# A change to a kernel

A Trainium2 kernel in raw Bass. Each change is traced through the code before it is run; then its result is given, and at the end why.

## The inputs

From the reference program:

~~~python
D_MODEL = 2048
BATCH = 1
SEQ = 256
DEPTH = 1
CHUNK = 64
EPS = 1e-6
A_HEADS = 8
A_DK = 128
A_DV = 128
A_CONV = 4
A_QK = A_HEADS * A_DK
A_V = A_HEADS * A_DV
B_HEADS = 4
B_DK = 128
B_DV = 256
B_GATE_RANK = 16
B_GATE_NORM = 16.0
B_QK = B_HEADS * B_DK
B_V = B_HEADS * B_DV
N_GROUPS = 4
EXP_PER_GROUP = 8
N_EXPERTS = N_GROUPS * EXP_PER_GROUP
TOPK_IN_GROUP = 2
D_FF_EXPERT = 512
ROW_BLOCK = 128
IN_SPLITS = (A_QK, A_QK, A_V, A_V, A_HEADS, A_HEADS,
             B_QK, B_QK, B_V, B_V, B_GATE_RANK, D_MODEL, D_MODEL)
IN_COLS = 2 * A_QK + 2 * A_V + 2 * A_HEADS + 2 * B_QK + 2 * B_V + B_GATE_RANK + 2 * D_MODEL
kernel_name = "hybrid_gdn_gla_hiermoe_block"
_drawn_inputs = setup_inputs
def setup_inputs(seed: int = 0) -> dict:
    key = jax.random.key(seed)
    ks = jax.random.split(key, 24)
    L, D = DEPTH, D_MODEL
    nrm = jax.random.normal
    dt = jnp.exp(jax.random.uniform(ks[4], (L, A_HEADS)) * (jnp.log(0.1) - jnp.log(0.001)) + jnp.log(0.001))
    return {
        "x": nrm(ks[0], (BATCH, SEQ, D), jnp.float32),
        "norm_mix": 1.0 + 0.01 * nrm(ks[1], (L, D)),
        "w_in": nrm(ks[2], (L, D, IN_COLS)) * D ** -0.5,
        "conv_a": nrm(ks[3], (L, A_CONV, 2 * A_QK + A_V)) * A_CONV ** -0.5,
        "a_log": jnp.log(jax.random.uniform(ks[5], (L, A_HEADS), minval=1.0, maxval=16.0)),
        "dt_bias": dt + jnp.log(-jnp.expm1(-dt)),
        "a_norm": 1.0 + 0.01 * nrm(ks[6], (L, A_DV)),
        "w_gk2": nrm(ks[7], (L, B_GATE_RANK, B_QK)) * B_GATE_RANK ** -0.5,
        "b_gk": 0.1 * nrm(ks[8], (L, B_QK)),
        "b_norm": 1.0 + 0.01 * nrm(ks[9], (L, B_DV)),
        "w_oa": nrm(ks[10], (L, A_V, D)) * A_V ** -0.5,
        "w_ob": nrm(ks[11], (L, B_V, D)) * B_V ** -0.5,
        "w_out": nrm(ks[12], (L, D, D)) * D ** -0.5,
        "norm_ffn": 1.0 + 0.01 * nrm(ks[13], (L, D)),
        "w_rg": nrm(ks[14], (L, D, N_GROUPS)) * D ** -0.5,
        "b_rg": 0.01 * nrm(ks[15], (L, N_GROUPS)),
        "w_re": nrm(ks[16], (L, D, N_GROUPS, EXP_PER_GROUP)) * D ** -0.5,
        "b_re": 0.01 * nrm(ks[17], (L, N_GROUPS, EXP_PER_GROUP)),
        "w1": nrm(ks[18], (L, N_EXPERTS, D, D_FF_EXPERT)) * D ** -0.5,
        "w3": nrm(ks[19], (L, N_EXPERTS, D, D_FF_EXPERT)) * D ** -0.5,
        "w2": nrm(ks[20], (L, N_EXPERTS, D_FF_EXPERT, D)) * D_FF_EXPERT ** -0.5,
        "norm_final": 1.0 + 0.01 * nrm(ks[21], (D,)),
    }
def setup_inputs(seed=0):
    import zlib
    import numpy as np
    out = dict(_drawn_inputs(seed))
    spreads = {}
    factors = {'norm_mix': 3.005,
     'a_norm': 8.0,
     'b_norm': 4.419,
     'norm_ffn': 3.853,
     'b_rg': 64.0,
     'b_re': 39.336,
     'norm_final': 30.522}
    for name, (base, spread) in spreads.items():
        noise = np.random.default_rng([zlib.crc32(name.encode()), seed]).standard_normal(out[name].shape)
        drawn = base * np.exp(spread * noise) if base else spread * noise
        out[name] = __import__('jax').numpy.asarray(drawn.astype(out[name].dtype))
    for name, factor in factors.items():
        out[name] = (out[name] * factor).astype(out[name].dtype)
    return out
~~~

## The kernel

This version passes the check below. Parts that the changes do not touch are left out, as marked.

~~~python
from contextlib import ExitStack
import concourse.bass as bass
from concourse import mybir
F32 = mybir.dt.float32
F32R = mybir.dt.float32r
I32 = mybir.dt.int32
ALU = mybir.AluOpType
ACT = mybir.ActivationFunctionType
AX = mybir.AxisListType
P = 128
D = 2048
SEQ = 256
NM = SEQ // P
KT = D // P
CB = 512
# ... lines 16 to 18 left out
CT = 4
CHUNK = CT * CB
HALF = D // 2
BCH = KT // CT
EPS = 1e-6
A_HEADS, A_D, TAPS = 8, 128, 4
B_HEADS, B_DK, B_DV, RANK = 4, 128, 256, 16
GATE_NORM = 16.0
GH = 4
# ... lines 28 to 34 left out
C_BQ = C_BETA + 2 * A_HEADS
# ... lines 36 to 41 left out
NSM = 2 * A_HEADS + RANK
# ... lines 43 to 52 left out
BLOCKS = ([("gla", i, C_BQ + CB * i) for i in (2, 3, 0, 1, 4, 5)]
# ... lines 54 to 58 left out
def by_channel(b):
    which, i, _ = BLOCKS[b]
# ... lines 61 to 65 left out
RING_A = 4
NSPLIT = 3
# ... lines 68 to 73 left out
GLA_STEPS = (["rbc", "small", "cw", "smallT", "blrT", "gc", "gkT", "lv_eye"]
             + [f"lv{b}" for b in LEVELS] + ["kd", "bS", "bo0", "bo1", "obT0", "obT1"])
GDN_STEPS = (["gcb", "ktok", "A", "PT", "vtok", "ssq", "Y1"]
             + [f"{w}{b}" for b in LEVELS[1:] for w in ("Tt", "Y", "dU") if b > 2 or w != "Tt"]
             + ["u0", "wT", "S", "v1", "oi", "o", "oaT"])
# ... lines 79 to 84 stand in the diff
     "lv4": 2, "lv8": 1, "lv16": 2, "lv32": 1, "lv64": 2, "kd": 1, "bo1": 3},
] + [
    {f"{k}.0": v for k, v in
     {"gcb": 9, "PT": 2, "ssq": 2, "dU2": 1, "dU4": 1, "dU8": 1, "dU16": 1, "dU32": 1,
# ... lines 89 to 93 left out
def fillers():
# ... lines 95 to 102 left out
    assert q == len(BLOCKS) * BCH
    return out
FILL = fillers()
def build(nc, x, norm_mix, w_in, conv_a, a_log, dt_bias, a_norm, w_gk2, b_gk, b_norm, w_oa, w_ob, w_out,
# ... lines 107 to 113 stand in the diff
    w1_v = w1[0].rearrange("e (p k) f -> e p (k f)", k=KT)
    w3_v = w3[0].rearrange("e (p k) f -> e p (k f)", k=KT)
    w2_v = w2[0].rearrange("e (p t) n -> e p (t n)", t=FT)
    w2_h = w2[0].rearrange("e (p t) n -> e p t n", t=FT)
    with ExitStack() as ctx:
        semaphores = {}
        def sem(name):
            if name not in semaphores:
                semaphores[name] = ctx.enter_context(nc.semaphore(name))
            return semaphores[name]
        FREE = 53200
        ARENA = nc.sbuf_base + (-nc.sbuf_base) % 32
        arena = ctx.enter_context(nc.sbuf_tensor("arena", [P, FREE], F32))
# ... lines 127 to 129 left out
        def split_tensor(name, at, size):
# ... lines 131 to 133 left out
        hTh = split_tensor("hT_hi", H0, KT * SEQ).rearrange("p (k t) -> p k t", k=KT)
        H1 = H0 + KT * SEQ
        hTl = split_tensor("hT_lo", H1, KT * SEQ).rearrange("p (k t) -> p k t", k=KT)
        OAB = H1 + KT * SEQ
# ... lines 138 to 140 left out
        obT = obT_f.rearrange("p (k t) -> p k t", k=A_HEADS)
        RM = at
        MIX = 6 * NM * CB + 12840 + 4 * NM * CB
        RA = RM + MIX
        ringA, at = cut(RA, RING_A * CHUNK)
        ringA = ringA.rearrange("p (s n) -> p s n", s=RING_A)
        w_hi, w_lo = [], []
# ... lines 148 to 157 left out
        x1 = arena[:, OAB:OAB + NM * D].rearrange("p (m d) -> p m d", m=NM)
        at = consts
        ident, at = cut(at, P)
# ... lines 161 to 170 left out
        zs, at = cut(at, NM * NSM)
        nmix, at = cut(at, KT)
# ... lines 173 to 179 left out
        beta, at = cut(at, half16)
# ... lines 181 to 192 left out
        ssqk, at = cut(at, 16)
# ... lines 194 to 202 left out
        nfft, at = cut(at, KT)
        ssp, at = cut(at, NM * NC)
# ... lines 205 to 210 stand in the diff
        zs3 = zs.rearrange("p (m c) -> p m c", m=NM)
        def mh(t):
            return t.rearrange("p (m h) -> p m h", m=NM)
# ... lines 214 to 217 left out
        LAST = RM + MIX - 4 * NM * CB
        Z0, _ = cut(LAST, 4 * NM * CB)
        xs0 = Z0.rearrange("p (m d) -> p m d", m=NM)
# ... lines 221 to 236 left out
        T_ = names
        def zsl(which, i):
# ... lines 239 to 242 left out
            base = {"gla": Z1, "gdn0": Z0, "gdn1": Z1}[which]
# ... lines 244 to 253 left out
        h2, _ = cut(H1, NM * D)
# ... lines 255 to 296 left out
        def bank(i, n=CB):
            return psum[:, i * CB:i * CB + n]
        def pair(step):
            return psum[:, (4 + 2 * (STEPS.index(step) % 2)) * CB:(4 + 2 * (STEPS.index(step) % 2)) * CB + 2 * CB]
        def drained(step):
            base, _, g = step.partition(".")
            g = int(g or 0)
            if base[0] == "Y" and base != "Y1":
                return "Y", 2 * (g * 6 + LEVELS.index(int(base[1:])))
            if base in ("Y1",) or base[:2] == "dU":
                return "U", g * 7 + (1 if base == "Y1" else LEVELS.index(int(base[2:])) + 1)
            if base[:2] == "Tt":
# ... lines 309 to 321 stand in the diff
            return f"pair{i % 2}_full", i // 2 + 1
        def wait(eng, what):
            eng.wait_ge(sem(what[0]), what[1])
        U3 = "p (u t) -> p u t"
        HP = P // 2
# ... lines 327 to 349 left out
        class Splitter:
            def __init__(self, split, evacuate, lag=0):
                self.x, self.blocks, self.split, self.evacuate, self.lag = 0, 0, split, evacuate, lag
            def follow(self, end):
                while self.x < end:
                    if self.x + NSPLIT < CHUNKS:
                        self.split(self.x + NSPLIT)
                    self.x += 1
                    self.evacuate_to(self.x - self.lag)
            def evacuate_to(self, end):
                while self.blocks < min(end, CH_MIX) // BCH:
                    self.evacuate(self.blocks)
                    self.blocks += 1
            def before(self, step, most=CHUNKS):
                i = STEPS.index(step)
                end, last = chunks_before(i), chunks_before(i - 1) if i else 0
                self.seen = end
                self.follow(min(end - min(1, end - last), self.x + most))
                if most == CHUNKS:
                    self.evacuate_to(end)
            def rest(self):
# ... lines 371 to 391 stand in the diff
                if c >= PRE:
                    for h in range(BCH):
                        load(x, win_v[:, h * CT:(h + 1) * CT, C_MB + c * CB:C_MB + (c + 1) * CB])
                        x += 1
                for v in (woa_v, wob_v):
                    for h in range(A_HEADS // CT):
                        load(x, v[:, h * CT:(h + 1) * CT, c * CB:(c + 1) * CB])
                        x += 1
            for c in range(NC):
# ... lines 401 to 407 stand in the diff
            assert x == CHUNKS
            def load_pair(pair, n, u, lo, hi):
                for j in range(lo, hi):
                    part, e = divmod(j, 2)
                    v, q = ((w1_v, w3_v, w2_v)[part // 2], part % 2)
                    slot = (PER_PAIR * u + j) % RING_M
                    sp.wait_ge(sem("slotM_free"), n * PER_PAIR + (PER_PAIR * u + j + 1))
# ... lines 415 to 422 left out
            wait(sp, ("mT", NC))
            load_quarters(0, EARLY_SLOTS)
            wait(sp, ("chunk", CHUNKS))
            load_quarters(EARLY_SLOTS, RING_M - 1)
            wait(sp, ("ss2", 1))
            wait(sp, ("logits", NC))
# ... lines 429 to 431 left out
            wait(sp, ("rounds_ready", 1))
# ... lines 433 to 441 left out
            def last_slot(j, piece):
                slot = (PER_PAIR + j) % RING_M
                if piece == 0:
                    sp.wait_ge(sem("slotM_free"),
                               more_rounds * (PAIRS * PER_PAIR) + ((PAIRS - 1) * PER_PAIR + j + 1))
                return ringM[slot], f"slotM{slot // 2}"
            for piece in range(2):
                for e in range(2):
                    slot, name = last_slot(RING_M - 2 + e, piece)
                    sp.dma_start(slot[:, piece * D:(piece + 1) * D],
                                 w3_v[2 * (PAIRS - 1) + e, :, (2 + piece) * D:(3 + piece) * D])\
                        .then_inc(sem("part_in" if piece else name), 16)
            for half in range(2):
                for piece, (t0, t1) in enumerate(((0, 2), (2, 4)) if half == 0 else ((0, 2), (2, 3), (3, 4))):
                    for e in range(2):
                        slot, name = last_slot(RING_M + 2 * half + e, piece)
                        sp.dma_start(slot[:, t0 * HALF:t1 * HALF].rearrange("p (t n) -> p t n", t=t1 - t0),
                                     w2_h[2 * (PAIRS - 1) + e, :, t0:t1, half * HALF:(half + 1) * HALF])\
                            .then_inc(sem(f"w2_tail{half + piece - 1}" if piece else name), 16)
            sp.wait_ge(sem("slotM_free"), more_rounds * (PAIRS * PER_PAIR) + (PAIRS * PER_PAIR + RING_M - 4))
            sp.dma_start(nfin, norm_final.partition_broadcast(P)).then_inc(sem("nfin_in"), 16)
            for m in range(NM):
                for h, name in enumerate(("y_lo", "y_hi")):
                    wait(sp, (name, m + 1))
# ... lines 466 to 469 left out
        def _(pool):
# ... lines 471 to 480 left out
                                    pattern=[[-1, P]], channel_multiplier=1).then_inc(sem("ident"), 1)
            link(nc.gpsimd.affine_select(out=upT, in_=upT, compare_op=ALU.is_ge, fill=0.0, base=0,
                                         pattern=[[1, P]], channel_multiplier=-1))
            def masks(upper):
# ... lines 485 to 487 left out
                for part in range(2):
                    for b in LEVELS:
                        mb = P // (2 * b)
                        if upper:
                            base, st = ((-1000, [[-2 * b, mb], [1000, 2], [0, b]]) if part == 0
                                        else (b - 1, [[2 * b, mb], [0, 2], [0, b]]))
                        else:
                            base, st = ((-b, [[-2 * b, mb], [-1000, 2], [0, b]]) if part == 0
# ... lines 496 to 508 left out
            def small(dst, src, name):
# ... lines 510 to 539 left out
            for g in range(NG):
# ... lines 541 to 550 left out
                nc.gpsimd.tensor_tensor(rqk[:, 8:16], ssqk[:, 8:16], pw[:, 8:16], ALU.pow).then_inc(sem("rqk"), 1)
# ... lines 552 to 574 left out
                wait(pool, ("ssqk", g + 1))
# ... lines 576 to 578 left out
                link(nc.gpsimd.tensor_tensor(rms[:, 0:8], rms[:, 0:8], rqk[:, 0:8], ALU.mult))
                link(nc.gpsimd.tensor_tensor(rms[:, 0:8], rms[:, 0:8], rqk[:, 0:8], ALU.mult))
# ... lines 581 to 587 stand in the diff
            small(nfft, norm_ffn[0].rearrange("(k p) -> p k", k=KT), "wr_in")
            pool.wait_ge(sem("wr_in"), 48)
            nc.gpsimd.tensor_tensor(wr, wr, nfft.unsqueeze(2).to_broadcast([P, KT, GROUPS + NE]), ALU.mult)\
# ... lines 591 to 624 left out
            for k in range(2):
                cs = slice(k * CB, (k + 1) * CB)
# ... lines 627 to 635 left out
        def _(act):
            def high(x):
                act.wait_ge(sem(f"raw{x % RING_A}"), 16 * (x // RING_A + 1))
                if x >= NSPLIT:
                    act.wait_ge(sem("chunk"), x - NSPLIT + 1)
                nc.scalar.activation(w_hi[x % NSPLIT], ringA[:, x % RING_A, :], ACT.Copy).then_inc(sem("w_hi"), 1)
            def evac(b):
                if by_channel(b):
                    return
                which, i, _ = BLOCKS[b]
                act.wait_ge(sem("chunk"), BCH * (b + 1))
# ... lines 647 to 651 left out
                for m in range(NM):
                    if which in ("gateA", "gateB"):
                        j = nc.scalar.activation(dst[:, m, :], bank(2 * (b % 2) + m), ACT.Tanh,
                                                 scale=rstdh[:, m:m + 1])
                    else:
                        j = nc.scalar.activation(dst[:, m, :], bank(2 * (b % 2) + m), ACT.Copy,
                                                 scale=rstd[:, m:m + 1])
                j.then_inc(sem("z"), 1)
            def result(step):
                sp_.before(step)
                wait(act, full(step))
# ... lines 663 to 708 stand in the diff
            nc.scalar.activation(alog, alog, ACT.Exp)
            act.wait_ge(sem("softplus_a"), 1)
            nc.scalar.activation(na, na, ACT.Ln, bias=1.0).then_inc(sem("softplus_a"), 1)
            sp_.before("gc")
            wait(act, ("gate_cols", 2))
# ... lines 714 to 721 left out
            for i, b in enumerate(LEVELS):
# ... lines 723 to 727 left out
                nc.scalar.activation(T_["bE"], T_["bE"], ACT.Exp, scale=1.0 / GATE_NORM).then_inc(sem("bE"), 1)
                if i:
                    sp_.before(f"lv{LEVELS[i - 1]}")
            sp_.before("lv64")
# ... lines 732 to 747 stand in the diff
            for g in range(NG):
                s = f".{g}"
# ... lines 750 to 758 left out
                for i in CONV_ORDER:
                    wait(act, evicted(6 + 4 * g + i))
                    for h in range(GH):
                        j = nc.scalar.activation(T_[f"zT{i}"].rearrange("p (h t) -> p h t", h=GH)[:, h, :],
                                                 c[i].rearrange("p (h t) -> p h t", h=GH)[:, h, :], ACT.Copy,
                                                 scale=cwv[:, i, g * GH + h, TAPS - 1:TAPS])
                    j.then_inc(sem("tap0"), 1)
                for at, i in enumerate(CONV_ORDER):
                    sp_.before("ktok" + s, most=2 if at else 3)
                    act.wait_ge(sem("conv"), 3 * g + at + 1)
                    nc.scalar.activation(c[i], T_[f"zT{i}"], ACT.Tanh, scale=0.5).then_inc(sem("tconv"), 1)
                wait(act, ("Dn", g + 1))
                nc.scalar.activation(T_["Dm"], T_["Dm"], ACT.Exp, scale=-1.0).then_inc(sem("expD"), 1)
# ... lines 772 to 776 left out
                nc.scalar.activation(T_["zT0"], pair("ktok" + s), ACT.Copy).then_inc(sem("ktok"), 1)
# ... lines 778 to 792 left out
                nc.scalar.activation(T_["T"][:, 0:512], pair("u0" + s)[:, 0:512], ACT.Copy).then_inc(sem("u0"), 1)
# ... lines 794 to 796 left out
                wait(act, full("S" + s))
                nc.scalar.activation(T_["aS"], pair("S" + s)[:, 0:512], ACT.Copy).then_inc(sem("a_S"), 1)
                wait(act, full("v1" + s))
                nc.scalar.activation(T_["T"][:, 512:1024], pair("v1" + s)[:, 0:512], ACT.Copy).then_inc(sem("v1"), 1)
                nc.scalar.activation(T_["L1"], Zb[:, 3 * 1024:4 * 1024], ACT.Tanh, scale=0.5).then_inc(sem("tz"), 1)
                sp_.before("o" + s)
                wait(act, ("a_o", g + 1))
# ... lines 804 to 817 left out
                    act.wait_ge(sem("chunk"), a_at)
# ... lines 819 to 831 left out
                    act.wait_ge(sem("x1"), 2 * c + m + 1)
# ... lines 833 to 917 left out
        def _(dve):
# ... lines 919 to 925 left out
            stt = nc.vector.scalar_tensor_tensor
            def low(x):
                dve.wait_ge(sem("w_hi"), x + 1)
                tt(w_lo[x % RING_A], ringA[:, x % RING_A, :], w_hi[x % NSPLIT].bitcast(F32), ALU.subtract)\
                    .then_inc(sem("w_lo"), 1)
            def result(step):
                sp_.before(step)
                wait(dve, full(step))
# ... lines 934 to 951 stand in the diff
                which, i, _ = BLOCKS[b]
                dve.wait_ge(sem("chunk"), BCH * (b + 1))
                if which == "gdn1" and i == 0:
                    wait(dve, ("obT", 2))
                dst, scale = zsl(which, i), rbc
                if which == "gla":
                    dve.wait_ge(sem("rbc"), 1)
                    wait(dve, full("cw"))
                    dst, scale = (T_["bqT"], rbcq) if i == 0 else (T_["bkT"], rbc)
                banks = psum[:, 2 * (b % 2) * CB:(2 * (b % 2) + 2) * CB]
# ... lines 962 to 973 stand in the diff
            wait(dve, ("ident", 1))
            wait(dve, ("rstd", 1))
            for m in range(NM):
                i = ts(rdiag[:, m * P:(m + 1) * P], ident, rstd[:, m:m + 1], None, ALU.mult)
            i.then_inc(sem("rdiag"), 1)
            sp_.follow(FIRST_BLOCKS * BCH)
            result("rbc")
            nc.vector.tensor_copy(rbc, pair("rbc")[:, 0:SEQ])
            ts(rbcq, pair("rbc")[:, 0:SEQ], QSCALE, None, ALU.mult).then_inc(sem("rbc"), 1)
# ... lines 983 to 992 stand in the diff
            wait(dve, ("softplus_a", 2))
            link(stt(xa, xa, 0.0, na, ALU.max, ALU.add))
            link(tt(mh(xa), mh(xa), alog.unsqueeze(1).to_broadcast([P, NM, A_HEADS]), ALU.mult))
            ts(gdec, xa, -1.0, None, ALU.mult).then_inc(sem("gdec"), 1)
            result("gc")
            link(nc.vector.tensor_copy(gcol, pair("gc")[:, 0:half16]))
            tt(gdif, pair("gc")[:, half16:2 * half16], gcol, ALU.subtract).then_inc(sem("gate_cols"), 1)
# ... lines 1000 to 1004 left out
            tt(b4, pair("gkT").rearrange("p (h t) -> p h t", h=B_HEADS),
               bgk.unsqueeze(2).to_broadcast([P, B_HEADS, SEQ]), ALU.add).then_inc(sem("gkx"), 1)
            dve.wait_ge(sem("gkx"), 1)
            stt(T_["bE"], T_["bT"], -1.0, T_["bT"], ALU.mult, ALU.min).then_inc(sem("gkn"), 1)
# ... lines 1009 to 1038 left out
            for i, b in enumerate(LEVELS):
# ... lines 1040 to 1048 left out
                tt(eup, bup, ref, ALU.subtract).then_inc(sem("bdist"), 1)
# ... lines 1050 to 1067 left out
            result("lv64")
            q4 = qm.rearrange("p (h n t) -> p h n t", h=B_HEADS, n=NM)
# ... lines 1070 to 1076 stand in the diff
            dve.wait_ge(sem("b_sq"), 1)
            nc.vector.reduce_sum(rms[:, 0:4], T_["bqT"].rearrange("p (h e) -> p h e", h=B_HEADS), axis=AX.X)
# ... lines 1079 to 1089 left out
            for i in range(2):
                if i:
                    wait(dve, full(f"obT{i}"))
# ... lines 1093 to 1098 left out
                j.then_inc(sem("obT"), 1)
            for g in range(NG):
# ... lines 1101 to 1128 left out
                for at, w in enumerate(CONV_ORDER):
                    dve.wait_ge(sem("tconv"), 3 * g + at + 1)
                    stt(c[w], c[w], 1.0, T_[f"zT{w}"], ALU.add, ALU.mult).then_inc(sem("silu"), 1)
# ... lines 1132 to 1163 left out
                ts(ssqk[:, 0:8], pair("ssq" + s)[:, 0:8], 4 * EPS, None, ALU.add).then_inc(sem("ssqk"), 1)
# ... lines 1165 to 1194 left out
                   mh(eg)[:, 1, hs_g].unsqueeze(2).to_broadcast([P, GH, P]), ALU.mult).then_inc(sem("inter"), 1)
                wait(dve, full("o" + s))
                nc.vector.tensor_copy(u4(T_["Y"])[:, :, 0, :], u4(pair("o" + s))[:, :, 0, :])
                dve.wait_ge(sem("inter"), g + 1)
                tt(u4(T_["Y"])[:, :, 1, :], u4(pair("o" + s))[:, :, 1, :], units(T_["inter"], GH), ALU.add)\
                    .then_inc(sem("a_o"), 1)
# ... lines 1201 to 1216 left out
            for i, o in enumerate((oaT_f, obT_f)):
                dve.wait_ge(sem("o_hi"), i + 1)
                tt(o_lo[i], o, o_hi[i].bitcast(F32), ALU.subtract).then_inc(sem("o_lo"), 1)
            def low_columns(j):
                c = MERGE[j][0]
                dve.wait_ge(sem("mTh"), j + 1)
                stt(hTl[:, CT * c:CT * (c + 1), :].rearrange("p k t -> p (k t)"), psum[:, 6 * CB:8 * CB], 0.5,
                    hTh[:, CT * c:CT * (c + 1), :].rearrange("p k t -> p (k t)").bitcast(F32), ALU.mult,
                    ALU.subtract).then_inc(sem("mT"), 1)
            for j, (c, a_at, b_at, end) in enumerate(MERGE):
                cs = slice(c * CB, (c + 1) * CB)
# ... lines 1228 to 1230 left out
                dve.wait_ge(sem("chunk"), b_at)
# ... lines 1232 to 1235 left out
                dve.wait_ge(sem("chunk"), end)
# ... lines 1237 to 1246 left out
                tt(gateA[:, :, cs], gateA[:, :, cs], tyb, ALU.add).then_inc(sem("merged"), 1)
# ... lines 1248 to 1252 left out
            for c in range(NC):
                cs = slice(c * CB, (c + 1) * CB)
                sp_.follow(CH_MERGE + BCH * (c + 1))
                for m in range(NM):
                    if c == NC - 1 and m == 0:
                        wait(dve, ("first_part", 1))
# ... lines 1259 to 1265 stand in the diff
            nc.vector.memset(above[:, :, 0, EPG:EPG + 1], 0.0)
# ... lines 1267 to 1303 left out
            tt(m_(rt["d"]), lg, gm, ALU.subtract).then_inc(sem("r_diff"), 1)
# ... lines 1305 to 1320 left out
            tt(rt["dm"], rt["m2"], rt["m1"], ALU.subtract).then_inc(sem("r_diff"), 1)
# ... lines 1322 to 1407 left out
        def _(pe):
            mm, tr = nc.tensor.matmul, nc.tensor.transpose
# ... lines 1410 to 1415 left out
            def chunk(x, m_banks, lhs, k0, start, stop, rows0=False):
                pe.wait_ge(sem("w_lo"), x + 1)
                wh, wl = w_hi[x % NSPLIT], w_lo[x % RING_A]
                for m in range(NM):
                    for k in range(CT):
                        cs, ms = slice(k * CB, (k + 1) * CB), slice(m * P, (m + 1) * P)
# ... lines 1422 to 1427 left out
                i.then_inc(sem("chunk"), 1)
            def chunk_by_channel(x, b, h):
                pe.wait_ge(sem("w_lo"), x + 1)
                wh, wl = w_hi[x % NSPLIT], w_lo[x % RING_A]
                banks = psum[:, 2 * (b % 2) * CB:(2 * (b % 2) + 2) * CB]
                for k in range(CT):
                    for head in range(GH):
                        o = banks[:, head * SEQ:(head + 1) * SEQ]
                        cs = slice(k * CB + head * P, k * CB + (head + 1) * P)
# ... lines 1437 to 1441 left out
                i.then_inc(sem("chunk"), 1)
# ... lines 1443 to 1451 left out
                    project(x)
            def keep_running(times):
# ... lines 1454 to 1480 stand in the diff
            wait(pe, ("rdiag", 1))
            done("rbc", mm(pair("rbc")[:, 0:SEQ], ones, rdiag, start=True, stop=True))
# ... lines 1483 to 1491 left out
            fill("small")
            open_pair("cw")
            pe.wait_ge(sem("small_in"), SMALL)
            for j in range(3 * A_HEADS):
# ... lines 1496 to 1509 stand in the diff
            fill("blrT")
            open_pair("gc")
            pe.wait_ge(sem("pool_setup"), 1)
            wait(pe, ("gdec", 1))
            mm(pair("gc")[:, 0:half16], upT, gdec, start=True, stop=True)
            done("gc", mm(pair("gc")[:, half16:2 * half16], ones, gdec, start=True, stop=True))
# ... lines 1516 to 1522 stand in the diff
            done("gkT", i)
            fill("gkT")
            open_pair("lv_eye")
            wait(pe, evicted(3))
            for u in range(GU):
                sl = slice(u * P, (u + 1) * P)
                for r in range(2):
                    part = slice(u * P + r * HP, u * P + (r + 1) * HP)
# ... lines 1531 to 1534 left out
            for j, b in enumerate(LEVELS):
# ... lines 1536 to 1538 left out
                for u in range(GU):
# ... lines 1540 to 1543 left out
                    else:
                        for r in range(2):
                            part = slice(u * P + r * HP, u * P + (r + 1) * HP)
# ... lines 1547 to 1551 left out
            for h in range(B_HEADS):
                i = tr(pair("kd")[:, h * P:(h + 1) * P], T_["kdT"][:, h * P:(h + 1) * P], ident)
            done("kd", i)
            fill("kd")
# ... lines 1556 to 1562 stand in the diff
                       start=True, stop=True)
            done("bS", i)
            fill("bS")
            wait(pe, ("attn", len(LEVELS)))
            for n in range(NM):
# ... lines 1568 to 1574 stand in the diff
                    o = pair(st)[:, h * B_DV:(h + 1) * B_DV]
                    i = mm(o, T_["attn"][:, sl], vrow(n, h), start=True, stop=(n == 0))
                    if n:
                        i = mm(o, qm[:, sl], T_["bS"][:, h * B_DV:(h + 1) * B_DV], start=False, stop=True)
# ... lines 1579 to 1739 left out
                        pe.wait_ge(sem("x1"), 2 * c + m + 1)
# ... lines 1741 to 1745 left out
                pe.wait_ge(sem("x1"), 2 * (c + 1))
# ... lines 1747 to 1763 left out
                    pe.wait_ge(sem("x1"), 2 * (c - 1))
# ... lines 1765 to 1821 left out
            def last_down(n, u, arrived):
                def combine(k):
                    pe.wait_ge(sem("ylo"), n * NC + (k + 1))
                    for m in range(NM):
# ... lines 1826 to 1828 left out
                        ms = slice(m * P, (m + 1) * P)
                        mm(bank(j % 4), comb[u][:, ms], y_hi[k], start=True, stop=False)
                        mm(bank(j % 4), comb[u][:, ms], y_lo[k], start=False, stop=True).then_inc(sem("cmb"), 1)
                for piece in range(4):
                    half, tp = divmod(piece, 2)
                    if tp:
                        wait(pe, (f"w2_tail{half}", 32))
# ... lines 1836 to 1853 left out
            def expert_pair(n, it, u, more, first=False):
# ... lines 1855 to 1860 left out
                for w in range(2):
# ... lines 1862 to 1865 left out
                    for q in range(4):
# ... lines 1867 to 1871 left out
                                gather(n, q + 1, first=True)
                        if q % 2 == 0:
                            src = arrived(4 * w + q)
                        elif w and q == 3 and not more:
                            wait(pe, ("part_in", 48))
                        for k in range(CT * q, CT * q + CT):
                            for e in range(2):
                                if first:
                                    rows = src[q % 2][:, (e * CT + k % CT) * CB:(e * CT + k % CT + 1) * CB]
# ... lines 1881 to 1915 left out
                for k in range(NC):
# ... lines 1917 to 1920 left out
                    for m in range(NM):
                        if k >= 2:
                            pe.wait_ge(sem("xadd"), n * 8 + (8 + 2 * (k - 2) + m + 1))
                        ms = slice(m * P, (m + 1) * P)
# ... lines 1925 to 1957 left out
~~~

## The check

Each version is built for the chip and then run in the instruction-level simulator with its race detector on. The run must end, and the outputs must be finite and agree with the reference within bounds. A version can fail by a data race, a semaphore race, a deadlock, NaN or inf, wrong values, a read of memory that it has not written, or a refusal by the build. The simulator fills memory that was never written with NaN and refuses most reads of bytes that still belong to an earlier tile.

## Change 1, to the kernel above

~~~diff
--- before.py
+++ after.py
@@ -79,6 +79,7 @@
 STEPS = GLA_STEPS + [f"{s}.{g}" for g in range(NG) for s in GDN_STEPS]
 CONV_ORDER = (1, 0, 2)
 FIRST_BLOCKS = 2
+HALVED = 2
 SPAN_BLOCKS = [7, 4 + PRE, 1 + NC]
 SPANS = [
     {"small": 1, "smallT": 0, "cw": 1, "blrT": 2, "gc": 1, "gkT": 6, "lv_eye": 2, "lv1": 2, "lv2": 1,
@@ -107,7 +108,7 @@
           norm_ffn, w_rg, b_rg, w_re, b_re, w1, w3, w2, norm_final, y):
     x_v = x[0].rearrange("(m p) d -> p m d", p=P)
     y_v = y[0].rearrange("(m p) d -> p m d", p=P)
-    win_v = w_in[0].rearrange("(p k) n -> p k n", k=KT)
+    win_v = w_in[0].rearrange("(k p) n -> p k n", p=P)
     wout_v = w_out[0].rearrange("(k p) n -> p k n", p=P)
     woa_v = w_oa[0].rearrange("(k p) n -> p k n", p=P)
     wob_v = w_ob[0].rearrange("(k p) n -> p k n", p=P)
@@ -205,6 +206,7 @@
         bias, at = cut(at, GROUPS + NE)
         rbc, at = cut(at, SEQ)
         rbcq, at = cut(at, SEQ)
+        nmix_row = rbcq[0:KT, 0:P]
         rdiag, at = cut(at, NM * P)
         brg, bre = bias[:, 0:GROUPS], bias[:, GROUPS:GROUPS + NE]
         assert at <= FREE, at
@@ -309,13 +311,14 @@
                 return "T", g * 6 + LEVELS.index(int(base[2:]))
             if base[:2] == "lv":
                 return "attn_tmp", (1 if base == "lv_eye" else LEVELS.index(int(base[2:])) + 2)
-            alias = {"small": "small_t", "smallT": "zs", "o": "a_o", "bo0": "b_o", "bo1": "b_o", "obT0": "obT", "obT1": "obT",
-                     "ssq": "ssqk", "S": "a_S", "kd": "kdtok", "gc": "gate_cols", "oi": "inter", "gkT": "gkx"}
+            alias = {"small": "small_out", "smallT": "small_out", "blrT": "small_out", "o": "a_o", "kd": "gla_out",
+                     "bS": "gla_out", "bo0": "gla_out", "bo1": "gla_out", "obT0": "obT", "obT1": "obT", "ssq": "ssqk",
+                     "S": "a_S", "gc": "gate_cols", "oi": "inter", "gkT": "gkx"}
             if base == "ktok":
                 return "ktok", 2 * g + 2
             if base == "A":
                 return "A", 2 * g + 1
-            n = {"bo1": 2, "obT1": 2, "gc": 2}.get(base, 1)
+            n = {"smallT": 2, "blrT": 4, "bS": 2, "bo0": 4, "bo1": 5, "obT1": 2, "gc": 2}.get(base, 1)
             return alias.get(base, base), g + n
         def full(step):
             i = STEPS.index(step)
@@ -371,21 +374,30 @@
                 self.follow(self.seen)
         @block.sync
         def _(sp):
-            sp.dma_start(xs0[:, 0, :], x_v[:, 0, :]).then_inc(sem("x_in0"), 16)
-            sp.dma_start(nmix, norm_mix[0].rearrange("(p k) -> p k", k=KT)).then_inc(sem("nmix_in"), 16)
-            sp.dma_start(xs0[:, 1, :], x_v[:, 1, :]).then_inc(sem("x_in1"), 16)
             def load(x, src):
                 if x >= RING_A:
                     sp.wait_ge(sem("chunk"), x - RING_A + 1)
                 sp.dma_start(ringA[:, x % RING_A, :].rearrange("p (k n) -> p k n", k=CT), src)\
                     .then_inc(sem(f"raw{x % RING_A}"), 16)
-            _, _, c = BLOCKS[0]
-            for h, name in enumerate(("part_in", "raw0")):
-                sp.dma_start(ringA[:, 0, h * 2 * CB:(h + 1) * 2 * CB].rearrange("p (k n) -> p k n", k=2),
-                             win_v[:, 2 * h:2 * h + 2, c:c + CB]).then_inc(sem(name), 16)
-            x = 1
+            def load_half(x, half):
+                c, k = BLOCKS[0][2], x * CT + 2 * half
+                sp.dma_start(ringA[:, x, half * 2 * CB:(half + 1) * 2 * CB].rearrange("p (k n) -> p k n", k=2),
+                             win_v[:, k:k + 2, c:c + CB]).then_inc(sem(f"raw{x}" if half else f"half{x}"), 16)
+            def load_tokens(q):
+                cs = slice(q * CB, (q + 1) * CB)
+                sp.dma_start(xs0[:, :, cs], x_v[:, :, cs]).then_inc(sem(f"x_in{q}"), 16)
+            load_half(0, 0)
+            load_tokens(0)
+            load_half(0, 1)
+            load_tokens(1)
+            load_half(1, 0)
+            load_half(1, 1)
+            load_tokens(2)
+            x = HALVED
             for b, (_, _, c) in enumerate(BLOCKS):
-                for h in range(1 if b == 0 else 0, BCH):
+                for h in range(HALVED if b == 0 else 0, BCH):
+                    if (b, h) == (0, BCH - 1):
+                        load_tokens(3)
                     load(x, win_v[:, h * CT:(h + 1) * CT, c:c + CB])
                     x += 1
             for c, *_ in MERGE:
@@ -401,7 +413,7 @@
                 if c == 1:
                     wait(sp, ("o_lo", 2))
                     for m in range(NM):
-                        sp.dma_start(x1[:, m, :], x_v[:, m, :]).then_inc(sem("x_back"), 16)
+                        sp.dma_start(x1[:, m, :], x_v[:, m, :]).then_inc(sem(f"x_in{m}"), 16)
                 for h, *_ in MERGE:
                     load(x, wout_v[:, h * CT:(h + 1) * CT, c * CB:(c + 1) * CB])
                     x += 1
@@ -581,7 +593,7 @@
                 link(nc.gpsimd.tensor_scalar(rms[:, 0:8], rms[:, 0:8], 1.0 / A_D, EPS, ALU.mult, ALU.add))
                 link(nc.gpsimd.tensor_tensor(rmf[:, 0:8], rms[:, 0:8], pw[:, 0:8], ALU.pow))
                 nc.gpsimd.tensor_tensor(rmf[:, 0:8], rmf[:, 0:8], rqk[:, 0:8], ALU.mult).then_inc(sem("a_rf"), 1)
-            wait(pool, ("zs", 1))
+            wait(pool, ("small_out", 2))
             wr = wsm.rearrange("p (k c) -> p k c", k=KT)
             small(wr[:, :, 0:GROUPS], w_rg[0].rearrange("(k p) g -> p k g", k=KT), "wr_in")
             small(wr[:, :, GROUPS:GROUPS + NE], w_re[0].rearrange("(k p) g e -> p k (g e)", k=KT), "wr_in")
@@ -663,46 +675,52 @@
             def high_tokens(i):
                 act.wait_ge(sem("xTp"), i + 1)
                 for k in range(2):
-                    j = nc.scalar.activation(hTh[:, 2 * i + k, :], bank(i)[:, k * SEQ:(k + 1) * SEQ], ACT.Copy,
+                    j = nc.scalar.activation(hTh[:, 2 * i + k, :], bank(4 + i % 4)[:, k * SEQ:(k + 1) * SEQ], ACT.Copy,
                                              scale=nmix[:, 2 * i + k:2 * i + k + 1])
                 j.then_inc(sem("hTh"), 1)
+            def high_half(x, half):
+                act.wait_ge(sem(f"raw{x}" if half else f"half{x}"), 16)
+                cs = slice(half * 2 * CB, (half + 1) * 2 * CB)
+                nc.scalar.activation(w_hi[x][:, cs], ringA[:, x, cs], ACT.Copy)\
+                    .then_inc(sem("w_hi" if half else "half_hi"), 1)
+            act.dma_start(nmix_row, norm_mix[0].rearrange("(k p) -> k p", p=P)).then_inc(sem("nmix_in"), 16)
             wait(act, ("ident", 1))
             nc.scalar.activation(rqk[:, 0:NM], ident[:, 0:NM], ACT.Copy)
-            act.wait_ge(sem("nmix_in"), 16)
+            high_half(0, 0)
+            wait(act, ("nmix", 1))
             high_tokens(0)
-            act.wait_ge(sem("part_in"), 16)
-            nc.scalar.activation(w_hi[0][:, 0:2 * CB], ringA[:, 0, 0:2 * CB], ACT.Copy).then_inc(sem("first_half"), 1)
             high_tokens(1)
-            act.wait_ge(sem("raw0"), 16)
-            nc.scalar.activation(w_hi[0][:, 2 * CB:], ringA[:, 0, 2 * CB:], ACT.Copy).then_inc(sem("w_hi"), 1)
-            sp_ = Splitter(high, evac)
-            for x in range(1, NSPLIT):
-                high_tokens(2 * x)
-                high_tokens(2 * x + 1)
-                high(x)
+            high_half(0, 1)
+            high_half(1, 0)
+            high_half(1, 1)
+            for i in range(2, 6):
+                high_tokens(i)
+            high(2)
             high_tokens(6)
             high_tokens(7)
+            sp_ = Splitter(high, evac)
+            sp_.follow(1)
             for m in range(NM):
+                for q in range(CT):
+                    act.wait_ge(sem(f"x_in{q}"), 16)
                 nc.scalar.activation(Z1[:, m * D:(m + 1) * D], xs0[:, m, :], ACT.Square,
                                      accum_out=ss1[:, m:m + 1]).then_inc(sem("ss1"), 1)
-                if m == 0:
-                    sp_.follow(1)
             act.wait_ge(sem("small_in"), SMALL)
             nc.scalar.activation(small_w[0], wsm[:, 0:KT * NSM], ACT.Copy).then_inc(sem("small_split"), 1)
             sp_.follow(FIRST_BLOCKS * BCH)
             result("small")
             nc.scalar.activation(T_["bo"][0:NSM, 0:SEQ], pair("small")[0:NSM, 0:SEQ], ACT.Copy)\
-                .then_inc(sem("small_t"), 1)
+                .then_inc(sem("small_out"), 1)
             result("smallT")
             zp = pair("smallT")[:, 0:NM * NSM].rearrange("p (m c) -> p m c", m=NM)
             for m in range(NM):
                 i = nc.scalar.activation(zs3[:, m, :], zp[:, m, :], ACT.Copy, scale=rstd[:, m:m + 1])
-            i.then_inc(sem("zs"), 1)
-            act.wait_ge(sem("zs"), 1)
-            nc.scalar.activation(mh(beta), zs3[:, :, 0:A_HEADS], ACT.Tanh, scale=0.5).then_inc(sem("tbeta"), 1)
+            i.then_inc(sem("small_out"), 1)
+            act.wait_ge(sem("small_out"), 2)
+            nc.scalar.activation(mh(beta), zs3[:, :, 0:A_HEADS], ACT.Tanh, scale=0.5).then_inc(sem("small_out"), 1)
             result("blrT")
             nc.scalar.activation(T_["blrT"][0:RANK, :], pair("blrT")[0:RANK, 0:SEQ], ACT.Copy)\
-                .then_inc(sem("blrT"), 1)
+                .then_inc(sem("small_out"), 1)
             sp_.rest()
             wait(act, ("gate_cols", 1))
             nc.scalar.activation(na, na, ACT.Exp).then_inc(sem("softplus_a"), 1)
@@ -732,16 +750,16 @@
             wait(act, ("edges", 1))
             nc.scalar.activation(T_["bE"], T_["bE"], ACT.Exp, scale=1.0 / GATE_NORM).then_inc(sem("bE"), 1)
             result("kd")
-            nc.scalar.activation(T_["kdtok"], pair("kd")[:, 0:512], ACT.Copy).then_inc(sem("kdtok"), 1)
+            nc.scalar.activation(T_["kdtok"], pair("kd")[:, 0:512], ACT.Copy).then_inc(sem("gla_out"), 1)
             result("bS")
-            nc.scalar.activation(T_["bS"], pair("bS"), ACT.Copy).then_inc(sem("bS"), 1)
+            nc.scalar.activation(T_["bS"], pair("bS"), ACT.Copy).then_inc(sem("gla_out"), 1)
             bg = Z1[:, 4 * 1024:6 * 1024]
-            nc.scalar.activation(T_["bth"], bg, ACT.Tanh, scale=0.5).then_inc(sem("bth"), 1)
+            nc.scalar.activation(T_["bth"], bg, ACT.Tanh, scale=0.5).then_inc(sem("gla_out"), 1)
             for i in range(2):
                 result(f"bo{i}")
                 nc.scalar.activation(T_["bo"][:, i * 1024:(i + 1) * 1024], pair(f"bo{i}"), ACT.Copy)\
-                    .then_inc(sem("b_o"), 1)
-            act.wait_ge(sem("b_o"), 2)
+                    .then_inc(sem("gla_out"), 1)
+            act.wait_ge(sem("gla_out"), 5)
             wait(act, ("edges", 2))
             nc.scalar.activation(T_["bqT"], T_["bo"][:, 0:1024], ACT.Square)
             nc.scalar.activation(T_["bkT"], T_["bo"][:, 1024:2048], ACT.Square).then_inc(sem("b_sq"), 1)
@@ -934,18 +952,28 @@
             def low_tokens(i):
                 dve.wait_ge(sem("hTh"), i + 1)
                 for k in range(2):
-                    j = stt(hTl[:, 2 * i + k, :], bank(i)[:, k * SEQ:(k + 1) * SEQ], nmix[:, 2 * i + k:2 * i + k + 1],
-                            hTh[:, 2 * i + k, :].bitcast(F32), ALU.mult, ALU.subtract)
+                    j = stt(hTl[:, 2 * i + k, :], bank(4 + i % 4)[:, k * SEQ:(k + 1) * SEQ],
+                            nmix[:, 2 * i + k:2 * i + k + 1], hTh[:, 2 * i + k, :].bitcast(F32), ALU.mult, ALU.subtract)
                 j.then_inc(sem("hTl"), 1)
-            dve.wait_ge(sem("nmix_in"), 16)
+            def low_half(x, half):
+                dve.wait_ge(sem("w_hi" if half else "half_hi"), x + 1)
+                cs = slice(half * 2 * CB, (half + 1) * 2 * CB)
+                tt(w_lo[x][:, cs], ringA[:, x, cs], w_hi[x][:, cs].bitcast(F32), ALU.subtract)\
+                    .then_inc(sem("w_lo" if half else "half_lo"), 1)
+            wait(dve, ("nmixT", 1))
+            nc.vector.tensor_copy(nmix, bank(3)[:, 0:KT]).then_inc(sem("nmix"), 1)
+            low_half(0, 0)
+            dve.wait_ge(sem("nmix"), 1)
             low_tokens(0)
-            dve.wait_ge(sem("first_half"), 1)
-            tt(w_lo[0][:, 0:2 * CB], ringA[:, 0, 0:2 * CB], w_hi[0][:, 0:2 * CB].bitcast(F32), ALU.subtract)\
-                .then_inc(sem("first_half"), 1)
             low_tokens(1)
-            dve.wait_ge(sem("w_hi"), 1)
-            tt(w_lo[0][:, 2 * CB:], ringA[:, 0, 2 * CB:], w_hi[0][:, 2 * CB:].bitcast(F32), ALU.subtract)\
-                .then_inc(sem("w_lo"), 1)
+            low_half(0, 1)
+            low_half(1, 0)
+            low_half(1, 1)
+            for i in range(2, 6):
+                low_tokens(i)
+            low(2)
+            low_tokens(6)
+            low_tokens(7)
             def evac(b):
                 if not by_channel(b):
                     return
@@ -962,12 +990,6 @@
                 tt(dst.rearrange("p (h t) -> p h t", h=GH), banks.rearrange("p (h t) -> p h t", h=GH),
                    scale.unsqueeze(1).to_broadcast([P, GH, SEQ]), ALU.mult).then_inc(sem("zT"), 1)
             sp_ = Splitter(low, evac, lag=1)
-            for x in range(1, NSPLIT):
-                low_tokens(2 * x)
-                low_tokens(2 * x + 1)
-                low(x)
-            low_tokens(6)
-            low_tokens(7)
             sp_.follow(BCH)
             wait(dve, ("small_split", 1))
             tt(small_w[1], wsm[:, 0:KT * NSM], small_w[0].bitcast(F32), ALU.subtract).then_inc(sem("small_split"), 1)
@@ -983,10 +1005,10 @@
             result("cw")
             nc.vector.tensor_copy(cw, pair("cw")[:, 0:96]).then_inc(sem("cw"), 1)
             dve.wait_ge(sem("small_in"), SMALL)
-            wait(dve, ("zs", 1))
+            wait(dve, ("small_out", 2))
             link(tt(mh(xa), zs3[:, :, A_HEADS:2 * A_HEADS], dtb.unsqueeze(1).to_broadcast([P, NM, A_HEADS]), ALU.add))
             stt(na, xa, -1.0, xa, ALU.mult, ALU.min).then_inc(sem("gate_cols"), 1)
-            wait(dve, ("tbeta", 1))
+            wait(dve, ("small_out", 3))
             link(ts(beta, beta, 0.5, 0.5, ALU.mult, ALU.add))
             ts(bhalf, beta, 0.5, None, ALU.mult)
             sp_.rest()
@@ -1070,7 +1092,7 @@
             tt(q4[:, :, 1, :], T_["bqT"].rearrange("p (h n t) -> p h n t", h=B_HEADS, n=NM)[:, :, 1, :],
                eu[:, :, 1, :], ALU.mult).then_inc(sem("edges"), 1)
             sp_.before("bS")
-            dve.wait_ge(sem("bth"), 1)
+            dve.wait_ge(sem("gla_out"), 3)
             bg = Z1[:, 4 * 1024:6 * 1024]
             link(stt(T_["bth"], T_["bth"], 1.0, bg, ALU.add, ALU.mult))
             sp_.before("bo1")
@@ -1259,7 +1281,8 @@
                     else:
                         dve.wait_ge(sem("chunk"), CH_MERGE + BCH * (c + 1))
                     if c == 0 and m == 0:
-                        dve.wait_ge(sem("x_back"), 16 * NM)
+                        for half in range(NM):
+                            dve.wait_ge(sem(f"x_in{half}"), 32)
                     tt(x1[:, m, cs], bank(2 * (c % 2) + m), x1[:, m, cs], ALU.add).then_inc(sem("x1"), 1)
             nc.vector.memset(rt["restart_g"], 1.0)
             above = rt["above"].rearrange("p (m e j) -> p m e j", m=NM, e=2)
@@ -1454,27 +1477,44 @@
                 for _ in range(times):
                     tr(bank(0)[:, 0:P], ident, ident)
             pe.wait_ge(sem("ident"), 1)
-            keep_running(18)
-            for m in range(NM):
-                pe.wait_ge(sem(f"x_in{m}"), 16)
-                for i in range(8):
+            keep_running(10)
+            pe.wait_ge(sem("nmix_in"), 16)
+            tr(bank(3)[:, 0:KT], nmix_row, ident[0:KT, 0:KT]).then_inc(sem("nmixT"), 1)
+            keep_running(8)
+            def tokens(q):
+                pe.wait_ge(sem(f"x_in{q}"), 16)
+                for i in (2 * q, 2 * q + 1):
+                    if q >= 2:
+                        pe.wait_ge(sem("hTl"), i - 3)
                     for k in range(2):
-                        j = tr(bank(i)[:, (k * NM + m) * P:(k * NM + m + 1) * P], xs0[:, m, 2 * i + k::KT], ident)
-                    if m == NM - 1:
-                        j.then_inc(sem("xTp"), 1)
-            for half in range(2):
-                for m in range(NM):
-                    if half == 0:
-                        wait(pe, ("hTl", m + 1))
-                    if m == 0:
-                        wait(pe, ("w_lo", 1) if half else ("first_half", 2))
-                    for k in (2 * half, 2 * half + 1):
-                        cs, ms = slice(k * CB, (k + 1) * CB), slice(m * P, (m + 1) * P)
-                        mm(bank(m), hTh[:, k, ms], w_hi[0][:, cs], start=(k == 0), stop=False)
-                        mm(bank(m), hTh[:, k, ms], w_lo[0][:, cs], start=False, stop=False)
-                        i = mm(bank(m), hTl[:, k, ms], w_hi[0][:, cs], start=False, stop=False)
-            i.then_inc(sem("chunk"), 1)
-            for x in range(1, FIRST_BLOCKS * BCH):
+                        for m in range(NM):
+                            j = tr(bank(4 + i % 4)[:, (k * NM + m) * P:(k * NM + m + 1) * P],
+                                   xs0[:, m, (2 * i + k) * P:(2 * i + k + 1) * P], ident)
+                    j.then_inc(sem("xTp"), 1)
+            def half_chunk(x, half):
+                for part, (h, w) in enumerate(((hTh, w_hi), (hTh, w_lo), (hTl, w_hi))):
+                    if part == 0:
+                        pe.wait_ge(sem("hTh"), 2 * x + half + 1)
+                        pe.wait_ge(sem("w_hi" if half else "half_hi"), x + 1)
+                    elif part == 1:
+                        pe.wait_ge(sem("w_lo" if half else "half_lo"), x + 1)
+                    else:
+                        pe.wait_ge(sem("hTl"), 2 * x + half + 1)
+                    for m in range(NM):
+                        for k in (2 * half, 2 * half + 1):
+                            i = mm(bank(m), h[:, x * CT + k, m * P:(m + 1) * P], w[x][:, k * CB:(k + 1) * CB],
+                                   start=(x == 0 and half == 0 and part == 0 and k == 0), stop=False)
+                if half:
+                    i.then_inc(sem("chunk"), 1)
+            tokens(0)
+            half_chunk(0, 0)
+            tokens(1)
+            half_chunk(0, 1)
+            tokens(2)
+            half_chunk(1, 0)
+            tokens(3)
+            half_chunk(1, 1)
+            for x in range(HALVED, FIRST_BLOCKS * BCH):
                 if x < BCH:
                     wait(pe, ("hTl", 2 * x + 2))
                 project(x)
@@ -1496,14 +1536,14 @@
                 i = tr(pair("cw")[:, j * TAPS:(j + 1) * TAPS], convw[:, j * P:(j + 1) * P], ident[0:TAPS, 0:TAPS])
             done("cw", i)
             fill("cw")
-            wait(pe, ("small_t", 1))
+            wait(pe, ("small_out", 1))
             for m in range(NM):
                 i = tr(pair("smallT")[:, m * NSM:(m + 1) * NSM], T_["bo"][0:NSM, m * P:(m + 1) * P],
                        ident[0:NSM, 0:NSM])
             done("smallT", i)
             fill("smallT")
             open_pair("blrT")
-            wait(pe, ("zs", 1))
+            wait(pe, ("small_out", 2))
             for m in range(NM):
                 i = tr(pair("blrT")[0:RANK, m * P:(m + 1) * P], zs3[:, m, 2 * A_HEADS:NSM], ident)
             done("blrT", i)
@@ -1516,7 +1556,7 @@
             fill("gc")
             open_pair("gkT")
             pe.wait_ge(sem("small_in"), SMALL)
-            wait(pe, ("blrT", 1))
+            wait(pe, ("small_out", 4))
             for h in range(B_HEADS):
                 i = mm(pair("gkT")[:, h * SEQ:(h + 1) * SEQ], T_["wgk2"][0:RANK, h * P:(h + 1) * P],
                        T_["blrT"][0:RANK, :], start=True, stop=True)
@@ -1556,7 +1596,7 @@
             def vrow(n, h):
                 return zsl("gla", 2 + h // 2)[:, n, (h % 2) * B_DV:(h % 2 + 1) * B_DV]
             open_pair("bS")
-            wait(pe, ("kdtok", 1))
+            wait(pe, ("gla_out", 1))
             wait(pe, evicted(1))
             for h in range(B_HEADS):
                 i = mm(pair("bS")[:, h * B_DV:(h + 1) * B_DV], T_["kdtok"][:, h * P:(h + 1) * P], vrow(0, h),
@@ -1568,7 +1608,7 @@
                 st = f"bo{n}"
                 open_pair(st)
                 if n:
-                    wait(pe, ("bS", 1))
+                    wait(pe, ("gla_out", 2))
                 for h in range(B_HEADS):
                     u = h * NM + n
                     sl = slice(u * P, (u + 1) * P)
~~~

### Trace

1. The diff, hunk by hunk.
 - `HALVED = 2` is new.
 - `win_v` is now `"(k p) n -> p k n"`.
 - `nmix_row = rbcq[0:KT, 0:P]` aliases 16 partitions by 128 floats.
 - `drained`: steps small, smallT and blrT map to `small_out`, and kd, bS, bo0 and bo1 to `gla_out`, with new counts.
 - sync: the first loads become `load_half` on `half0`, `raw0`, `half1`, `raw1`, with `load_tokens(q)` on `x_in0..3`. The old first half on `part_in` goes, and so does the `nmix` load.
 - sync later: the x reload uses `x_in{m}` instead of `x_back`.
 - pool: waits on `small_out` 2.
 - ACT: `nmix_row` DMA, `high_half`, token banks `4 + i % 4`, merged semaphores.
 - DVE: `low_half`, the copy into `nmix`, the same banks, renamed waits, and `x_in{half}` at 32.
 - PE: transpose into bank 3, `tokens`, `half_chunk`, renamed waits.

2. Layout. The contraction index was p*KT+k and is now k*P+p. `win_v` gives row k*128+p. The tokens use `xs0[:, m, (2 * i + k) * P:(2 * i + k + 1) * P]`, so partition p of tile 2i+k holds feature (2i+k)*128+p. `nmix_row` holds k on partitions and p along the row, and its transpose gives nmix[p, k] = norm_mix[k*128+p]. All three agree. The load of the small columns of `w_in` is left out. Nothing printed contradicts its use of `win_v`.

3. `nmix_row`. The ACT DMA increments `nmix_in` by 16. PE waits for 16 and transposes [16,128] with `ident[0:KT, 0:KT]` into `bank(3)[:, 0:KT]`, a legal fp32 transpose. `nmixT` reaches 1, DVE copies out of PSUM and raises `nmix`. ACT and DVE both wait for `nmix` 1 before using it as a scale. Does the later write of `rbcq` race with this? DVE writes `rbcq` after its own wait on `nmixT`, which follows the PE read. Bank 3 is next written by block 1, after PE has waited for `hTl`, which DVE raises after the copy. `keep_running` stays in bank 0. Closed.

4. Weight halves. Slot 0: `half0` 16, `raw0` 16. Slot 1: `half1` 16, `raw1` 16. ACT raises `half_hi` to 1, `w_hi` to 1, `half_hi` to 2, `w_hi` to 2, then `high(2)` raises `w_hi` to 3. DVE raises `half_lo` and `w_lo` likewise, and `low(2)` waits for `w_hi` 3. The sync loop at b=0 runs h=2 (`load(2)`), then h=3 (`load_tokens(3)`, `load(3)`). x=4 waits for `chunk` 1 and takes `raw0` to 32, which `high(4)` expects from 16*(4//4+1). `high(3)` waits for `chunk` 1 before overwriting `w_hi[0]`, and that chunk is raised by the last product of `half_chunk(0, 1)`. Closed.

5. Token banks. Does tile group i=4 overwrite bank 4 while it is still read? PE waits `hTl` i-3: 1 for i=4, 2 for i=5, 3 for i=6, 4 for i=7. The DVE `low_tokens` of i-4 follows `hTh`, so both readers are done. Could this order lock up? tokens(0) needs `x_in0`. `half_chunk(0, 0)` needs `hTh` 1, `half_hi` 1, `half_lo` 1, `hTl` 1, all from i=0 and half 0. tokens(2) needs `hTl` 1 and 2, which DVE gives before its second weight half. `half_chunk(1, 0)` uses tiles 4 and 5, i=2, and waits for 3. `half_chunk(1, 1)` uses i=3 and waits for 4. ACT `high_tokens(4)` waits for `xTp` 5, raised by tokens(2), which precedes `half_chunk(1, 0)`. ACT `high_tokens(6)` needs tokens(3), which needs `hTl` 4. The order runs through.

6. Accumulation. `start` is true only at x=0, half 0, part 0, k=0, once per bank 0 and bank 1. That clears the whole bank and writes all 512 columns; every later product adds. `chunk` becomes 1 and 2, and `project(2)` continues after `hTl` 6. Correct. The `rbc` pair in banks 4 and 5 is opened after `hTl` 8, so no token reader remains.

7. `small_out`. ACT raises it at small (1), smallT (2), tanh of beta (3), blrT (4), all on one engine whose queue the Trainium skill calls strict FIFO. Waits: PE 1 for smallT, PE 2 for blrT, ACT 2, DVE 2 and 3, pool 2, PE 4 for gkT. `drained` gives 1, 2, 4. All match. `gla_out`: kd 1, bS 2, tanh 3, bo0 4, bo1 5. PE waits 1 and 2, DVE 3, ACT 5. `drained` gives 1, 2, 4, 5. All match.

8. `x_in0` and `x_in1` at 32. The first 16 each come from tokens 0 and 1. The reload is issued after sync waits for `o_lo` 2, long after PE and ACT passed their waits for 16. Each semaphore receives one more DMA, and DVE waits for 32 on both. Closed.

9. Removed increments. The old first load ran over `("part_in", "raw0")`, so its half 0 put 16 on `part_in`. The new `load_half` puts that half on `half0`. Who else uses `part_in`? The sync tail has `.then_inc(sem("part_in" if piece else name), 16)` for piece 1 and e = 0, 1, which is 32. The consumer is in `expert_pair`: `elif w and q == 3 and not more: wait(pe, ("part_in", 48))`. Before the change the total was 16+32 = 48, exactly the wait. After it the total is 32. No hunk of the diff changes the 48 or the tail increments.

10. Could a left-out line supply the missing 16? Such a line would be in the passing code too, giving it 64 in all. Then 48 could be reached with one of the two w3 pieces still in flight, which would be a race in a kernel that passes. The printed increments account for 48 exactly, so no other increment is indicated.

11. Effect. In the last expert pair, at w=1 and q=3 with `more` false, PE waits for 48 while `part_in` stays at 32. PE never issues the remaining w3 products, ACT and DVE get no results, `slotM_free` stops short, and the y stores on sync never become ready. This holds on every schedule, because it is a count and not a timing.

12. Weighing. The new opening sequence, the aliases and both merged semaphores close. The removed `part_in` increment is the one fault found, and it is certain. Nothing printed before that point should trip the race detector, so the forecast is that the run stops with PE stuck on `part_in`.

Verdict before the run: it deadlocks (chance of passing: 4 in 100).

### Result

The version deadlocked.

~~~text
DeadlockException: Deadlock detected!
simulate(): machine quiescent with 42 timeline(s) still parked — deadlock:
  core 0 I-1851: parked on SemWait { wait: SyncWait { sync_type: semaphore, id: 217, ant_name: Some("actT"), wait_mode: sem_ge_reg, wait_value: None, wait_reg: Some("Activation_tmp_1848") }, receive_overhead_ns: 8 }
  core 0 I-3102: parked on SemWait { wait: SyncWait { sync_type: semaphore, id: 119, ant_name: Some("slotM_free"), wait_mode: sem_ge_reg, wait_value: None, wait_reg: Some("DVE_tmp_3099") }, receive_overhead_ns: 7 }
  core 0 I-666: parked on SemWait { wait: SyncWait { sync_type: semaphore, id: 119, ant_name: Some("slotM_free"), wait_mode: sem_ge_reg, wait_value: None, wait_reg: Some("SP_tmp_663") }, receive_overhead_ns: 0 }
  core 0 I-9448: parked on SemWait { wait: SyncWait { sync_type: semaphore, id: 121, ant_name: Some("part_in"), wait_mode: sem_ge_imm, wait_value: Some(48), wait_reg: None }, receive_overhead_ns: 29 }
[cut]
~~~

## Trying a fix

Step 9 found this fault. I-9448 is PE's wait for `part_in` 48; `load_half` moved the opening 16 to `half0`, so only the two piece-1 loads count, 32. The parked `actT` and `slotM_free` waits likely follow from it. The wait must ask for 32.

~~~diff
--- before.py
+++ after.py
@@ -1914,5 +1914,5 @@
                             src = arrived(4 * w + q)
                         elif w and q == 3 and not more:
-                            wait(pe, ("part_in", 48))
+                            wait(pe, ("part_in", 32))
                         for k in range(CT * q, CT * q + CT):
                             for e in range(2):
~~~

Each of the two piece-1 w3 loads adds 16 to `part_in`, so 32 is reached only when both have landed, and PE can go on. No buffer or other count changes. The run had already reached the expert pairs, so the renamed waits before them let it through; wrong values there, or a left-out second wait on `part_in`, remain the small risk. Chance of passing: 93 in 100.

The patched version passed the check.

The run confirms the count: with the wait at 32 the program ends and its outputs agree; it was not run on a chip. The patch cures the fault, since 32 still requires both piece-1 loads to have landed, and it gives up no overlap and no part of the change. The forecast named a possible left-out second wait on `part_in`; the pass shows none that blocks.

## Why change 1 failed

The rule that decides the case is that a wait for a count above the sum of all increments is never met. It comes from the code and the message. Before the change the opening half load supplied 16 of the 48, so the tail wait was exact. The debugging page of the Trainium skill lists unsatisfiable semaphore waits as a cause of hangs, so a chip would hang there too (not run).

The trace in hindsight. The forecast of a deadlock was right, and steps 9 and 11 decided it; both hold on the count. Step 10 reasoned about left-out lines from the exact match; the failing run, which left the wait for 48 parked, settles that no left-out line supplies the missing 16. Step 11's `slotM_free` claim agrees with the two parked waits on it; its words on the y stores are not shown by the log. The patched version also settles the closures in steps 2 to 8 as far as the check goes, including the left-out small-column load of step 2 and the reload of step 8.

To carry over. When a change moves or removes an increment of a semaphore, list every other increment and wait of the old name across the whole kernel, and re-add the total against each absolute threshold, including waits far from the edited lines.
